# A change to a kernel

A Trainium2 kernel in Tile for eight cores. Each change is traced through the code before it is run; then its result is given, and at the end why.

## The inputs

From the reference program:

~~~python
D_MODEL = 1024
BATCH = 1
SEQ = 512
DEPTH = 2
CHUNK = 64
N_EVEN = (DEPTH + 1) // 2
N_ODD = DEPTH // 2
RMS_EPS = 1e-6
ROPE_THETA = 10000.0
DN_HEADS = 4
DN_DK = 128
DN_DV = 128
DN_CONV = 4
DN_QK = DN_HEADS * DN_DK
DN_V = DN_HEADS * DN_DV
DIFF_HEADS = 4
DIFF_HD = 64
DIFF_QK = DIFF_HEADS * 2 * DIFF_HD
DIFF_V = DIFF_HEADS * 2 * DIFF_HD
Q_BLOCK = 128
IN0_SPLITS = (3 * DN_QK if DN_QK == DN_V else 2 * DN_QK + DN_V, DN_HEADS, DN_HEADS, DN_V, DIFF_QK, DIFF_QK, DIFF_V)
IN0_WIDTH = sum(IN0_SPLITS)
MIX0_OUT = DN_V + DIFF_V
CA_HEADS = 16
CA_HD = D_MODEL // CA_HEADS
CA_LEFT_CHUNKS = 8
REL_CLIP = 256
D_FF = 2816
FFN_CONV = 3
kernel_name = "hybrid_deltanet_diffattn_chunkband_convffn"
_drawn_inputs = setup_float32
def setup_float32(seed: int = 0) -> dict:
    key = jax.random.key(0)
    ks = iter(jax.random.split(key, 40))
    def nrm(shape, scale):
        return jax.random.normal(next(ks), shape, jnp.float32) * scale
    def gain(shape):
        return 1.0 + nrm(shape, 0.02)
    dt = jnp.exp(jax.random.uniform(next(ks), (N_EVEN, DN_HEADS), jnp.float32, math.log(1e-3), math.log(1e-1)))
    return {
        "x": nrm((BATCH, SEQ, D_MODEL), 1.0),
        "even_norm_mix": gain((N_EVEN, D_MODEL)),
        "even_w_in": nrm((N_EVEN, D_MODEL, IN0_WIDTH), D_MODEL ** -0.5),
        "even_dn_conv": nrm((N_EVEN, DN_CONV, 2 * DN_QK + DN_V), DN_CONV ** -0.5),
        "even_dn_A_log": jnp.log(jax.random.uniform(next(ks), (N_EVEN, DN_HEADS), jnp.float32, 1.0, 16.0)),
        "even_dn_dt_bias": dt + jnp.log(-jnp.expm1(-dt)),
        "even_dn_norm": gain((N_EVEN, DN_DV)),
        "even_diff_lambda": nrm((N_EVEN, 4, DIFF_HD), 0.1),
        "even_diff_subln": gain((N_EVEN, 2 * DIFF_HD)),
        "even_w_out": nrm((N_EVEN, MIX0_OUT, D_MODEL), MIX0_OUT ** -0.5),
        "odd_norm_mix": gain((N_ODD, D_MODEL)),
        "odd_w_qkv": nrm((N_ODD, D_MODEL, 3 * CA_HEADS * CA_HD), D_MODEL ** -0.5),
        "odd_rel_bias": nrm((N_ODD, CA_HEADS, 2 * REL_CLIP + 1), 0.2),
        "odd_w_out": nrm((N_ODD, CA_HEADS * CA_HD, D_MODEL), (CA_HEADS * CA_HD) ** -0.5),
        "ffn_norm": gain((DEPTH, D_MODEL)),
        "ffn_w_in": nrm((DEPTH, D_MODEL, 2 * D_FF), D_MODEL ** -0.5),
        "ffn_conv_w": nrm((DEPTH, FFN_CONV, D_FF), FFN_CONV ** -0.5),
        "ffn_conv_b": nrm((DEPTH, D_FF), 0.01),
        "ffn_w_out": nrm((DEPTH, D_FF, D_MODEL), D_FF ** -0.5),
        "final_norm": gain((D_MODEL,)),
    }
def setup_float32(seed=0):
    import zlib
    import numpy as np
    out = dict(_drawn_inputs(seed))
    spreads = {}
    factors = {'even_dn_norm': 6.875,
     'even_diff_subln': 4.756,
     'odd_norm_mix': 8.0,
     'odd_rel_bias': 3.428,
     'ffn_norm': 3.089,
     'ffn_conv_b': 8.0,
     'final_norm': 2.828}
    for name, (base, spread) in spreads.items():
        noise = np.random.default_rng([zlib.crc32(name.encode()), seed]).standard_normal(out[name].shape)
        drawn = base * np.exp(spread * noise) if base else spread * noise
        out[name] = __import__('jax').numpy.asarray(drawn.astype(out[name].dtype))
    for name, factor in factors.items():
        out[name] = (out[name] * factor).astype(out[name].dtype)
    return out
def setup_inputs():
    return {k: jnp.asarray(v).astype(jnp.bfloat16) for k, v in setup_float32(0).items()}
~~~

## The kernel

This version passes the check below. Parts that the changes do not touch are left out, as marked.

~~~python
import contextlib
import math
import numpy as np
import ml_dtypes
import concourse.bass as bass
from concourse import mybir
ALLC = ("core_a", "core_b", "hbm")
F32 = mybir.dt.float32
BF = mybir.dt.bfloat16
HF = mybir.dt.float16
U16 = mybir.dt.uint16
I32 = mybir.dt.int32
# ... lines 13 to 15 left out
EPS = 1e-6
NEG = -1.0e30
GROUPS = [list(range(8))]
NP = 2
T = 512 // NP
TT = T // 128
# ... lines 22 to 36 left out
def _consts():
# ... lines 38 to 47 left out
    parts = [("ident", eye)]
    parts.append(("tri", (same & (j <= i)).astype(np.float32)))
    parts.append(("ups", (same & (j > i)).astype(np.float32)))
    parts.append(("mneg", np.where(same & (j <= i), 0.0, NEG).astype(np.float32)))
    parts.append(("d4", ((j // 4 == i // 4) & (j < i)).astype(np.float32)))
    parts.append(("s16", ((j // 16 == i // 16) & (j // 4 > i // 4)).astype(np.float32)))
# ... lines 54 to 61 left out
    return np.concatenate([a for _, a in parts], axis=1).astype(ml_dtypes.bfloat16)
# ... lines 63 to 66 left out
def kernel(tc, ins, outs):
# ... lines 68 to 71 left out
    with (
        tc.sbuf_pool(name="sb", bufs=1) as sb,
        tc.sbuf_pool(name="wk", bufs=2) as wk,
        tc.psum_pool(name="pp", bufs=8) as pp,
        contextlib.ExitStack() as ctxs,
    ):
        _body(tc, nc, ins, out, cdram, cb_np.shape[1], sb, wk, pp, ctxs)
def _body(tc, nc, ins, out, cdram, CN, sb, wk, pp, ctxs):
    V, S, G, PE = nc.vector, nc.scalar, nc.gpsimd, nc.tensor
    ET = mybir.EngineType
    ctxs.enter_context(tc.manual_schedule(engines={ET.PE, ET.DVE, ET.Activation, ET.SP}))
    z0cm = tc.sbuf_pool(name="z0", bufs=1)
# ... lines 84 to 89 stand in the diff
    rowsA = z0.tile([8, 128], BF, name="rowsA")
    S.dma_start(out=rowsA[:], in_=ins["even_norm_mix"][0].rearrange("(a p) -> a p", p=128))
# ... lines 92 to 98 stand in the diff
    wv0 = ins["even_w_in"][0].rearrange("(kt p) c -> p kt c", p=128)
    woff = pid * 128 + (pid // 4) * 1544
    W0 = [z0.tile([128, 8, 128], BF, name=f"w0_{j}") for j in range(3)]
    def load_w0(j):
# ... lines 103 to 129 stand in the diff
    SP.dma_start(out=rowsC[3:4, :], in_=ins["final_norm"][:].unsqueeze(0))
    rowsD = sb.tile([8, 352], BF, name="rowsD")
    SP.dma_start(out=rowsD[0:6, :], in_=ins["ffn_conv_w"].rearrange("l k c -> (l k) c"))
    SP.dma_start(out=rowsD[6:8, :], in_=ins["ffn_conv_b"][:, :])
    xo = sb.tile([128, 4, 128], BF, name="xo")
    SP.dma_start(out=xo[:], in_=ins["x"][0].rearrange("(t p) d -> p t d", p=128)[:, :, bass.ds(pid * 128, 128)])
    wo0 = sb.tile([128, 8, 128], BF, name="wo0")
    SP.dma_start(out=wo0[:], in_=ins["even_w_out"][0].rearrange("(kt p) c -> p kt c", p=128))
    WF, WD = [], []
    def load_ffn(l):
        w = sb.tile([128, 8, 2, 352], BF, name=f"wf{l}")
        src = ins["ffn_w_in"][l].rearrange("(kt p) c -> p kt c", p=128)
        for a in range(2):
            SP.dma_start(out=w[:, :, a, :], in_=src[:, :, bass.ds(pid * 352 + a * 2816, 352)])
        d = sb.tile([128, 3, 1024], BF, name=f"wd{l}")
        SP.dma_start(out=d[:, 0:2, :], in_=ins["ffn_w_out"][l][0:256].rearrange("(m p) c -> p m c", p=128))
        SP.dma_start(out=d[0:96, 2, :], in_=ins["ffn_w_out"][l][256:352])
# ... lines 147 to 151 left out
    for j in range(3):
        w = sb.tile([128, 8, 128], BF, name=f"w1_{j}")
        SP.dma_start(out=w[:], in_=wv1[:, :, bass.ds(pid * 128 + j * 1024, 128)])
        W1.append(w)
    scr = nc.dram_tensor("rbext", [2, 769], BF)
    SP.dma_start(out=scr[:, 256:769], in_=ins["odd_rel_bias"][0])
    for h in range(2):
        SP.dma_start(out=scr[h, 0:256].unsqueeze(1), in_=ins["odd_rel_bias"][0][h : h + 1, 0:1].to_broadcast([256, 1]))
    wo1 = sb.tile([128, 8, 128], BF, name="wo1")
    SP.dma_start(out=wo1[:], in_=ins["odd_w_out"][0].rearrange("(kt p) c -> p kt c", p=128))
    load_ffn(1)
    U = sb.tile([128, 2, 512], BF, name="U")
    for h in range(2):
        src = bass.AP(scr, h * 769 + 1, [[1, 128], [1, 512]])
        SP.dma_start(out=U[:, h, :], in_=src)
    pidc = nc.partition_id()
    ident = C("ident")
    onec = sb.tile([128, 1], BF, name="onec")
# ... lines 170 to 177 stand in the diff
    V.tensor_copy(idh[:], ident)
    def newton(v, n, scale, eps, name, pool=None, addc=None):
        a = wk.tile([128, n], F32, name=name + "a", tag="nwa")
        y = wk.tile([128, n], F32, name=name + "y", tag="nwy")
        t = wk.tile([128, n], F32, name=name + "t", tag="nwt")
        if addc is None:
            V.tensor_scalar(a[:], v, scale, eps, op0=ALU.mult, op1=ALU.add)
        else:
            V.scalar_tensor_tensor(a[:], v, scale, addc, op0=ALU.mult, op1=ALU.add)
        V.tensor_scalar(t[:].bitcast(I32), a[:].bitcast(I32), 1, None, op0=ALU.logical_shift_right)
        V.tensor_scalar(y[:].bitcast(I32), t[:].bitcast(I32), -1, 0x5F3759DF, op0=ALU.mult, op1=ALU.add)
        r = sb.tile([128, n], F32, name=name)
        for it in range(2):
            o = r if it == 1 else y
            V.tensor_tensor(t[:], y[:], y[:], op=ALU.mult)
# ... lines 193 to 198 stand in the diff
            PE.matmul(p_[:, t * 128 : (t + 1) * 128], lhsT=colt[:, t : t + 1].to_broadcast([128, 128]), rhs=idf[:], start=True, stop=True)
        S.activation(o, p_[:, 0 : n * 128], AF.Copy)
    prA = ps((128, 8), BF)
    PE.transpose(prA[:], rowsA[:], ident[0:8, 0:8])
    colA = sb.tile([128, 8], F32, name="colA")
    V.tensor_copy(colA[:], prA[:])
    ssq = z0.tile([128, 4], F32, name="ssq")
    junk = z0.tile([128, 1024], BF, name="junk")
    for t in range(3):
        S.activation(junk[:], x_sb[t][:], AF.Square, accum_out=ssq[:, t : t + 1])
    junk2 = z0.tile([128, 1024], BF, name="junk2")
    V.scalar_tensor_tensor(junk2[:], x_sb[3][:], 1.0, x_sb[3][:], op0=ALU.mult, op1=ALU.mult, accum_out=ssq[:, 3:4])
    xT = [z0.tile([128, 512], HF, name=f"xT{k}") for k in range(8)]
    xps = []
    for k in range(8):
        p_ = ps((128, 512), BF)
        for t in range(4):
            PE.transpose(p_[:, t * 128 : (t + 1) * 128], x_sb[t][:, k * 128 : (k + 1) * 128], ident)
        if k in (1, 3, 5):
# ... lines 218 to 224 stand in the diff
        p_ = ps()
        for k in range(8):
            PE.matmul(p_[:], lhsT=W0[j][:, k, :], rhs=xT[k][:], start=(k == 0), stop=(k == 7))
        return p_
    def pre_evac(j, p_, f=1.0):
        pre = z0.tile([128, 516], HF, name=f"pre{j}")
# ... lines 231 to 243 stand in the diff
    bc4 = lambda a: a.unsqueeze(1).to_broadcast([128, 4, 128])
    bc2 = lambda a: a.unsqueeze(1).to_broadcast([128, 2, 128])
    def silu2(o, z, n=512):
# ... lines 247 to 256 stand in the diff
            if gate is None:
                S.activation(on[:], po[tl], AF.Copy, scale=ro[:, tl : tl + 1])
# ... lines 259 to 295 stand in the diff
        def conv(j):
            pcv = ps()
            for a in range(4):
# ... lines 299 to 319 stand in the diff
            PE.matmul(pkk[:, sl], lhsT=kT[:, sl], rhs=kT[:, sl], start=True, stop=True)
# ... lines 321 to 331 stand in the diff
        V.reciprocal(sc[:], ssk[:])
# ... lines 333 to 338 stand in the diff
            for tl in range(2):
# ... lines 340 to 345 stand in the diff
        D4, ImD, ImDT, Nn, L16, L64 = ([z0.tile([128, 2, 128], HF, name=f"{n}{h}") for h in range(2)] for n in ("D4", "ImD", "ImDT", "Nn", "L16", "L64"))
        for h in range(2):
            for tl in range(2):
                PE.matmul(pD[h][:, tl * 128 : (tl + 1) * 128], lhsT=D4T[h][:, tl, :], rhs=idh[:], start=True, stop=True)
            S.activation(D4[h][:], v2(pD[h][:, 0:256]), AF.Copy)
            V.tensor_tensor(ImD[h][:], bc2(ident), v2(pD[h][:, 0:256]), op=ALU.add)
# ... lines 352 to 376 stand in the diff
            mm2(b[:, 0:256], D4[h], D4T[h])
            D2T[h] = ev("D2T", h, b[:, 0:256], S)
        next(fill)
        for h in range(2):
            b = ps()
            mm2(b[:, 0:256], D2T[h], ImD[h], add=ImD[h])
            mm2(b[:, 256:512], ImD[h], D2T[h], add=ImDT[h])
            XT[h] = ev("XTa", h, b[:, 256:512], V)
            X[h] = ev("Xa", h, b[:, 0:256], S)
        next(fill)
        for lv, L in enumerate((L16, L64)):
            M, MT, M2T, Y, YT = ([None] * 2 for _ in range(5))
# ... lines 389 to 394 left out
            next(fill)
            for h in range(2):
                b, b2 = ps(), ps()
                mm2(b[:, 256:512], MT[h], X[h], add=X[h])
                mm2(b[:, 0:256], M[h], MT[h])
                mm2(b2[:, 0:256], X[h], MT[h], add=XT[h])
                Y[h] = ev(f"Y{lv}", h, b[:, 256:512], V)
                M2T[h] = ev(f"M2T{lv}", h, b[:, 0:256], S)
                YT[h] = ev(f"YT{lv}", h, b2[:, 0:256], V if h else S)
            next(fill)
            for h in range(2):
                b = ps()
                mm2(b[:, 256:512], Y[h], M2T[h], add=YT[h])
                XT[h] = ev(f"XTb{lv}", h, b[:, 256:512], V)
                if lv == 0:
                    mm2(b[:, 0:256], M2T[h], Y[h], add=Y[h])
# ... lines 411 to 418 stand in the diff
                PE.matmul(bw[:, tl * 128 : (tl + 1) * 128], lhsT=tt(XT[h], tl), rhs=kbg[:, 2 * h + tl, :], start=True, stop=True)
            w.append(ev("w", h, bw[:, 0:256], S))
            bu = ps()
            for tl in range(2):
                PE.matmul(bu[:, tl * 128 : (tl + 1) * 128], lhsT=tt(XT[h], tl), rhs=vb[:, 2 * h + tl, :], start=True, stop=True)
            u.append(ev("u", h, bu[:, 0:256], V))
        for h in range(2):
            for half in range(2):
                pA = ps((128, 256))
                for tl in range(2):
                    t, o = 2 * h + tl, half * 64
                    PE.matmul(pA[:, tl * 128 : (tl + 1) * 128], lhsT=w[h][o : o + 64, tl, :], rhs=kd[o : o + 64, t, :], start=True, stop=True)
                dst = An[:, 4 * h : 4 * h + 4, :].rearrange("p (t c) m -> p c t m", c=2)[:, half]
                if half:
                    V.tensor_scalar(dst, v2(pA[:]), -1.0, None, op0=ALU.mult)
                else:
                    S.activation(dst, v2(pA[:]), AF.Copy, scale=-1.0)
            pq = ps((128, 256))
            for tl in range(2):
                PE.matmul(pq[:, tl * 128 : (tl + 1) * 128], lhsT=w[h][:, tl, :], rhs=qkT[:, 2 * h + tl, :], start=True, stop=True)
            q_ = z0.tile([128, 256], HF, name=f"Qp{h}")
            V.tensor_tensor(q_[:], qd[:, h * 256 : (h + 1) * 256], pq[:], op=ALU.subtract)
            Qp.append(q_)
        Sp = None
        ssn = z0.tile([128, 4], F32, name="ssn")
        pend = []
        for t in range(4):
            h, tl = divmod(t, 2)
            po = ps((128, 128))
            for cc in range(2):
                c, o = 2 * t + cc, cc * 64
                if c < 7:
                    pS = ps((128, 128))
                    PE.matmul(pS[:], lhsT=kd[o : o + 64, t, :], rhs=u[h][o : o + 64, tl, :], start=True, stop=(Sp is None))
                    if Sp is not None:
                        PE.matmul(pS[:], lhsT=An[:, c, :], rhs=Sp[:], start=False, stop=True)
                PE.matmul(po[o : o + 64, :], lhsT=qkT[:, t, o : o + 64], rhs=u[h][:, tl, :], start=True, stop=(Sp is None))
                if Sp is not None:
                    PE.matmul(po[o : o + 64, :], lhsT=Qp[h][:, tl * 128 + o : tl * 128 + o + 64], rhs=Sp[:], start=False, stop=True)
                if c < 7:
                    Sn = z0.tile([128, 128], HF, name=f"S{c}")
                    if Sp is None:
                        V.tensor_copy(Sn[:], pS[:])
                    else:
                        V.scalar_tensor_tensor(Sn[:], Sp[:], glb[:, c : c + 1], pS[:], op0=ALU.mult, op1=ALU.add)
                    Sp = Sn
            sq_ = wk.tile([128, 128], BF, name="sqo", tag="sqo")
            S.activation(sq_[:], po[:], AF.Square, accum_out=ssn[:, t : t + 1])
# ... lines 467 to 483 stand in the diff
        skd = z0.tile([128, 4], F32, name="skd")
        V.tensor_tensor(skd[:], cxp[:, 4:8], sc[:], op=ALU.mult)
# ... lines 486 to 504 stand in the diff
        vb = z0.tile([128, 4, 128], HF, name="vb")
# ... lines 506 to 513 stand in the diff
            PE.matmul(pqk[:, sl], lhsT=kT[:, sl], rhs=y[0][:, sl], start=True, stop=True)
# ... lines 515 to 543 stand in the diff
        def rope(j):
            pr_ = ps()
            PE.matmul(pr_[:], lhsT=C("rot"), rhs=P0[j][:, 4:516], start=True, stop=True)
            a_ = wk.tile([128, 512], F32, name="ra", tag="ra")
            b_ = wk.tile([128, 512], F32, name="rb", tag="rb")
            G.tensor_tensor(a_[:], P0[j][:, 4:516], cs[:, 0:512], op=ALU.mult)
            V.tensor_tensor(b_[:], pr_[:], cs[:, 512:1024], op=ALU.mult)
            rp[j] = z0.tile([128, 512], HF, name=f"rope{j}")
            V.tensor_tensor(rp[j][:], a_[:], b_[:], op=ALU.add)
# ... lines 553 to 555 left out
        p_ = ps()
        for t in range(4):
            for k in range(8):
                PE.matmul(p_[:, t * 128 : (t + 1) * 128], lhsT=xT[k][:, t * 128 : (t + 1) * 128], rhs=W0[2][:, k, :], start=(k == 0), stop=(k == 7))
            S.activation(vt[:, t, :], p_[:, t * 128 : (t + 1) * 128], AF.Copy, scale=r0[:, t : t + 1])
# ... lines 561 to 564 left out
        V.tensor_reduce(ls[:], lp[:], axis=AX.X, op=ALU.add)
        S.activation(ls[:], ls[:], AF.Exp)
        lam = z0.tile([128, 1], F32, name="lam")
        V.scalar_tensor_tensor(lam[:], ls[:, 0:1], LAM_INIT, ls[:, 1:2], op0=ALU.add, op1=ALU.subtract)
# ... lines 569 to 571 left out
        V.tensor_scalar(sw[:], colB[:, 13:14], 1.0 - LAM_INIT, None, op0=ALU.mult)
        sm = z0.tile([128, 2, 4], F32, name="sm")
        ssn = z0.tile([128, 4], F32, name="ssn2")
        addc = z0.tile([128, 4], F32, name="addc2")
        PM, AA, AT_, OO = {}, {}, {}, {}
        def score(t):
            L = (t + 1) * 128
            for m in range(2):
                p_ = ps()
                PE.matmul(p_[:, 0:L], lhsT=rp[0][m * 64 : m * 64 + 64, t * 128 : L], rhs=rp[1][m * 64 : m * 64 + 64, 0:L], start=True, stop=False)
                PE.matmul(p_[:, L - 128 : L], lhsT=ident, rhs=C("amask"), start=False, stop=True)
# ... lines 583 to 585 left out
                S.activation(P_[:, 0:L], p_[:, 0:L], AF.Exp, bias=nm[:], accum_out=sm[:, m, t : t + 1])
                PM[t, m] = P_
        def comb(t):
# ... lines 589 to 593 left out
            V.scalar_tensor_tensor(A[:, 0:L], PM[t, 1][:, 0:L], c_[:], PM[t, 0][:, 0:L], op0=ALU.mult, op1=ALU.add)
            AA[t] = A
            V.scalar_tensor_tensor(addc[:, t : t + 1], sm[:, 0, t : t + 1], EPS, sm[:, 0, t : t + 1], op0=ALU.mult, op1=ALU.mult)
        def trans(t):
            pt = ps((128, 512), HF)
            L = (t + 1) * 128
            for b in range(t + 1):
                PE.transpose(pt[:, b * 128 : (b + 1) * 128], AA[t][:, b * 128 : (b + 1) * 128], idh[:])
            AT_[t] = wk.tile([128, 512], HF, name="AT", tag="AT0")
            S.activation(AT_[t][:, 0:L], pt[:, 0:L], AF.Copy)
        def pv(t):
# ... lines 605 to 607 left out
            sq_ = wk.tile([128, 128], BF, name="sqo", tag="sqo")
            S.activation(sq_[:], po[:], AF.Square, accum_out=ssn[:, t : t + 1])
            OO[t] = z0.tile([128, 128], F32, name=f"oo{t}")
            V.tensor_copy(OO[t][:], po[:])
        for i in range(4 + 3):
# ... lines 613 to 618 left out
            if 0 <= i - 3 < 4:
                t = i - 3
                pv(t)
                if t % TT == TT - 1:
                    p = t // TT
                    sl = slice(p * TT, (p + 1) * TT)
                    tokens_out(p, [OO[x][:] for x in range(p * TT, (p + 1) * TT)], ssn[:, sl], addc[:, sl], None, None, sw[:], "f")
    with tc.If(pidc < 4) as cmp:
        deltanet()
    with cmp.Else():
# ... lines 629 to 657 stand in the diff
    PE.transpose(prC[:, 0:4], rowsC[:], ident[0:4, 0:4])
    for m, kc in enumerate(KC):
        PE.transpose(prC[0:kc, 4 + 8 * m : 12 + 8 * m], rowsD[:, m * 128 : m * 128 + kc], ident[0:8, 0:8])
    col = sb.tile([128, 32], F32, name="col")
    V.tensor_copy(col[:, 0:20], prC[:, 0:20])
    V.tensor_copy(col[0:96, 20:28], prC[0:96, 20:28])
    hb = sb.tile([128, 32], F32, name="hb")
    V.tensor_scalar(hb[:, 0:20], col[:, 0:20], 0.5, None, op0=ALU.mult)
    V.tensor_scalar(hb[0:96, 20:28], col[0:96, 20:28], 0.5, None, op0=ALU.mult)
    xres = []
    p_ = ps((128, 512), BF)
    for t in range(4):
        PE.transpose(p_[:, t * 128 : (t + 1) * 128], xo[:, t, :], ident)
    for p in range(NP):
        xr = sb.tile([128, T], F32, name=f"xr0_{p}")
        S.activation(xr[:], p_[:, p * T : (p + 1) * T], AF.Copy)
        xres.append(xr)
    DG = []
    for l in range(2):
        d = sb.tile([128, 9, 128], BF, name=f"fdg{l}")
        DG.append(d)
    def build_dg(l):
        for m, kc in enumerate(KC):
            for a in range(3):
                r_ = 4 + 8 * m + 3 * l + a
                V.tensor_scalar(DG[l][0:kc, 3 * m + a, :], ident[0:kc, :], col[0:kc, r_ : r_ + 1], None, op0=ALU.mult)
    build_dg(0)
    xres_ = xres
    def addx(p, lhs, key_in, key_out, gi, half):
        src = DST[key_in, p]
        p_ = ps()
        for k in range(8):
            PE.matmul(p_[:, 0:T], lhsT=lhs(k), rhs=src[:, k, :], start=(k == 0), stop=(k == 7))
        xn = z1.tile([128, T], F32, name=f"xr{key_out}_{p}", tag=f"xr{p}_{key_out in ('xb', 'xd')}")
        V.scalar_tensor_tensor(xn[:], p_[:, 0:T], half, xres_[p][:], op0=ALU.mult, op1=ALU.add)
        xres_[p] = xn
        sq = wk.tile([128, 512], BF, name="sq", tag="sq")
        S.activation(sq[:, 0:T], xn[:], AF.Square)
        xg = z1.tile([128, W], U16, name=f"xg{key_out}_{p}")
        V.tensor_scalar(xg[:, 0:T].bitcast(HF), xn[:], col[:, gi : gi + 1], None, op0=ALU.mult)
        yield
        for t in range(TT):
            PE.matmul(p_[:, T + t : T + t + 1], lhsT=sq[:, t * 128 : (t + 1) * 128], rhs=onec[:], start=True, stop=True)
        V.tensor_copy(xg[:, T:W].bitcast(F32), p_[:, T : T + TT])
        gather((key_out, p), xg)
        yield
    def rms_r(key, p):
        xa = DST[key, p]
        ms = wk.tile([128, TT], F32, name="ms", tag="ms")
        V.tensor_reduce(ms[:], xa[:].bitcast(F32)[:, :, T // 2 : T // 2 + TT].rearrange("p r t -> p t r"), axis=AX.X, op=ALU.add)
        return newton(ms[:], TT, 1.0 / 1024, EPS, f"r{key}_{p}")
    def rb_of(r, key, p):
        rb = wk.tile([128, T], F32, name=f"rbc{key}_{p}", tag="rbc")
        bcast(r, TT, rb[:])
        return rb
    def ffn(l, p, key, out_key):
        xa = DST[key, p][:].bitcast(HF)
# ... lines 715 to 718 left out
        rb = None
# ... lines 720 to 727 left out
        def conv(m, dst):
            kc = KC[m]
            for a in range(3):
                PE.matmul(dst, lhsT=DG[l][0:kc, 3 * m + a, 0:kc], rhs=gu[l][m][0:kc, 0, c0 - 2 + a : c0 - 2 + a + T], start=(a == 0), stop=(a == 2))
# ... lines 732 to 745 left out
        rb = rb_of(r, key, p)
# ... lines 747 to 796 left out
    def qkv(p):
        xa = DST["xb", p][:].bitcast(HF)
        r = rms_r("xb", p)
        p_ = ps()
# ... lines 801 to 805 left out
        rb = rb_of(r, "xb", p)
# ... lines 807 to 816 left out
    def attn(p):
# ... lines 818 to 835 left out
        def scale(i):
# ... lines 837 to 841 left out
        def trans(i):
            t, h = units[i]
            pt = ps((128, 512), HF)
# ... lines 845 to 848 left out
            S.activation(A_[:, 0:L], pt[:, 0:L], AF.Copy)
            AT_[i] = A_
        def pv(i):
# ... lines 852 to 857 left out
            if h == 1:
                tl = t - p * TT
                V.tensor_copy(o1[:, tl * 128 : (tl + 1) * 128], PO[t][:])
        for i in range(n_u + 3):
            if i < n_u:
                score(i)
            if 0 <= i - 1 < n_u:
                scale(i - 1)
# ... lines 866 to 869 left out
            if i == n_u + 2:
                gather(("ob", p), o1)
            yield
    def final(p):
        xa = DST["xd", p][:].bitcast(HF)
        r = rms_r("xd", p)
        for t in range(TT):
            p_ = ps((128, 1024), HF)
            for k in range(8):
                PE.transpose(p_[:, k * 128 : (k + 1) * 128], xa[:, k, t * 128 : (t + 1) * 128], idh[:])
            ob = wk.tile([128, 1024], BF, name="ob", tag="ob")
            V.tensor_scalar(ob[:, 0:512], p_[:, 0:512], r[:, t : t + 1], None, op0=ALU.mult)
            S.activation(ob[:, 512:1024], p_[:, 512:1024], AF.Copy, scale=r[:, t : t + 1])
            tok = p * T + t * 128
            nc.sync.dma_start(out=out[0, tok : tok + 128, :], in_=ob[:])
            yield
    def run(g, n=99):
        for _ in range(n):
            if next(g, g) is g:
                return
    def weave(a, b, na=1, nb=1):
        done = [False, False]
        while not all(done):
            for i, (g, n) in enumerate(((a, na), (b, nb))):
                for _ in range(n):
                    if next(g, g) is g:
                        done[i] = True
    wo = lambda w: lambda k: w[:, k, :]
# ... lines 898 to 903 stand in the diff
    run(fB, 5)
    run(rA, 1)
    run(fB, 1)
    run(rA)
    run(fB)
    build_dg(1)
    run(qkv(0))
    rB = addx(1, eye, "ra", "xb", 2, 0.5)
# ... lines 912 to 919 left out
    oA = addx(0, wo(wo1), "ob", "xc", 1, 1.0)
# ... lines 921 to 925 left out
    fA = ffn(1, 0, "xc", "rb")
    oB = addx(1, wo(wo1), "ob", "xc", 1, 1.0)
# ... lines 928 to 932 left out
    fB = ffn(1, 1, "xc", "rb")
    rA = addx(0, eye, "rb", "xd", 3, 0.5)
# ... lines 935 to 940 left out
    run(addx(1, eye, "rb", "xd", 3, 0.5))
    run(final(1))
~~~

## The check

Each version is built for the chip and then run in the instruction-level simulator with its race detector on. The run must end, and the outputs must be finite and agree with the reference within bounds. A version can fail by a data race, a semaphore race, a deadlock, NaN or inf, wrong values, a read of memory that it has not written, or a refusal by the build. The simulator fills memory that was never written with NaN and refuses most reads of bytes that still belong to an earlier tile. Tile gives a tile its slot at its first write; tiles of one tag take their slots in the order in which the code first writes them, while other ready work may be reordered; a deadlock over slots is found when the kernel is built. The race detector takes semaphore waits and drains, with what follows from them, as order. Queue order serves between TensorE's matmuls and transposes, except in the row-tile case below; on another engine it does not order a compute instruction's write after an earlier compute instruction's read, whatever the distance. It also counts as data races, when nothing orders them, two engines on one PSUM bank and 32-partition quadrant, reads included; two matmuls from different row tiles of one tiling mode into one bank and quadrant; and two Pool instructions in which different Q7 cores both read or both write the same 16 partitions, the cores being counted from each operand's start partition. A wait on an engine's compute instruction covers its earlier compute instructions. Most reads of SBUF or PSUM bytes last written under another tensor's name are refused, padding included.

## Change 1, to the kernel above

~~~diff
--- before.py
+++ after.py
@@ -84,6 +84,19 @@
     def ps(shape=(128, 512), dt=F32):
         return pp.tile(list(shape), dt, name="ps", tag="ps")
     SP = nc.sync
+    W = T + 2 * TT
+    DST = {}
+    for p in range(NP):
+        DST["oa", p] = sb.tile([128, 8, T], HF, name=f"agoa_{p}")
+        DST["xa", p] = sb.tile([128, 8, W], U16, name=f"agxa_{p}")
+    keys = list(DST)
+    cc = [ctxs.enter_context(contextlib.ExitStack())]
+    SEM = {}
+    def open_block(ks):
+        cc[0] = blocks.enter_context(tc.collective(replica_groups=GROUPS, shared_outs=[DST[k][:] for k in ks], sems=len(ks)))
+        SEM.update({k: cc[0].sems[i] for i, k in enumerate(ks)})
+    blocks = ctxs.enter_context(contextlib.ExitStack())
+    open_block(keys)
     z0 = z0cm.__enter__()
     cb = sb.tile([128, CN], BF, name="cb")
     S.dma_start(out=cb[:, 0:128], in_=cdram[:, 0:128])
@@ -92,7 +105,7 @@
     def C(n, a=0, b=None):
         o, w = CB[n]
         return cb[:, o + a : o + (w if b is None else b)]
-    x_sb = [z0.tile([128, 1024], BF, name=f"x{t}") for t in range(4)]
+    x_sb = [z0.tile([128, 1024], BF, name=f"x{t}", tag=f"x{t}") for t in range(4)]
     for t in range(4):
         SP.dma_start(out=x_sb[t][:], in_=ins["x"][0, t * 128 : (t + 1) * 128, :])
     pid = SP.partition_id()
@@ -103,27 +116,27 @@
         SP.dma_start(out=W0[j][:], in_=wv0[:, :, bass.ds(woff + j * 512, 128)])
     h4 = pid % 4
     load_w0(1)
+    wab = z0.tile([128, 8, 2], BF, name="wab")
+    SP.dma_start(out=wab[:, :, 0:1], in_=wv0[:, :, bass.ds(h4 + 1536, 1)])
+    SP.dma_start(out=wab[:, :, 1:2], in_=wv0[:, :, bass.ds(h4 + 1540, 1)])
     rowsB = z0.tile([14, 128], BF, name="rowsB")
     for j in (1, 0, 2):
         SP.dma_start(out=rowsB[4 * j : 4 * j + 4, :], in_=ins["even_dn_conv"][0][:, bass.ds(h4 * 128 + 512 * j, 128)])
     SP.dma_start(out=rowsB[12:13, :], in_=ins["even_dn_norm"][:, :])
     SP.dma_start(out=rowsB[13:14, :], in_=ins["even_diff_subln"][:, :])
-    wab = z0.tile([128, 8, 2], BF, name="wab")
-    SP.dma_start(out=wab[:, :, 0:1], in_=wv0[:, :, bass.ds(h4 + 1536, 1)])
-    SP.dma_start(out=wab[:, :, 1:2], in_=wv0[:, :, bass.ds(h4 + 1540, 1)])
     alog = z0.tile([128, 2], BF, name="alog")
     SP.dma_start(out=alog[:, 0:1], in_=ins["even_dn_A_log"][0:1, bass.ds(h4, 1)].to_broadcast([128, 1]))
     SP.dma_start(out=alog[:, 1:2], in_=ins["even_dn_dt_bias"][0:1, bass.ds(h4, 1)].to_broadcast([128, 1]))
     SP.dma_start(out=cb[:, 128:CN], in_=cdram[:, 128:CN])
     load_w0(0)
     load_w0(2)
+    wg = z0.tile([128, 8, 128], BF, name="w0_g")
+    SP.dma_start(out=wg[:], in_=wv0[:, :, bass.ds(h4 * 128 + 1544, 128)])
     cs = z0.tile([128, 1024], HF, name="cs")
     csd = nc.inline_tensor(_rope(), name="kcs")
     SP.dma_start(out=cs[:], in_=csd[:, :])
     lamt = z0.tile([128, 256], BF, name="lamt")
     SP.dma_start(out=lamt[:], in_=ins["even_diff_lambda"].rearrange("a b c -> a (b c)").to_broadcast([128, 256]))
-    wg = z0.tile([128, 8, 128], BF, name="w0_g")
-    SP.dma_start(out=wg[:], in_=wv0[:, :, bass.ds(h4 * 128 + 1544, 128)])
     rowsC = sb.tile([4, 128], BF, name="rowsC")
     SP.dma_start(out=rowsC[0:2, :], in_=ins["ffn_norm"][:, :])
     SP.dma_start(out=rowsC[2:3, :], in_=ins["odd_norm_mix"][:, :])
@@ -170,8 +183,15 @@
     V.memset(onec[:], 1.0)
     onef = sb.tile([128, 1], F32, name="onef")
     V.memset(onef[:], 1.0)
+    warm = sb.tile([128, 512], BF, name="warm")
+    V.memset(warm[:], 0.0)
+    def spin(n):
+        p_ = ps()
+        for _ in range(n):
+            PE.matmul(p_[:], lhsT=warm[:, 0:128], rhs=warm[:], start=True, stop=True)
     lnz = sb.tile([128, 1], F32, name="lnz")
-    S.activation(lnz[:], onef[:], AF.Ln)
+    S.activation(lnz[:], onef[:], AF.Exp)
+    spin(7)
     idf = sb.tile([128, 128], F32, name="idf")
     V.tensor_copy(idf[:], ident)
     idh = sb.tile([128, 128], HF, name="idh")
@@ -193,6 +213,23 @@
             V.scalar_tensor_tensor(t[:], t[:], -0.5, a[:], op0=ALU.mult, op1=ALU.mult)
             V.scalar_tensor_tensor(o[:], t[:], 1.5, y[:], op0=ALU.add, op1=ALU.mult)
         return r
+    def newton_g(v, n, scale, eps, name, addc=None):
+        a, y, t = (z0.tile([128, n], F32, name=name + q) for q in "ayt")
+        if addc is None:
+            G.tensor_scalar(a[:], v, scale, eps, op0=ALU.mult, op1=ALU.add)
+        else:
+            G.tensor_scalar(a[:], v, scale, None, op0=ALU.mult)
+            G.tensor_tensor(a[:], a[:], addc, op=ALU.add)
+        G.tensor_scalar(t[:].bitcast(I32), a[:].bitcast(I32), 1, None, op0=ALU.logical_shift_right)
+        G.tensor_scalar(y[:].bitcast(I32), t[:].bitcast(I32), -1, 0x5F3759DF, op0=ALU.mult, op1=ALU.add)
+        r = sb.tile([128, n], F32, name=name)
+        for it in range(2):
+            o = r if it == 1 else y
+            G.tensor_tensor(t[:], y[:], y[:], op=ALU.mult)
+            G.tensor_tensor(t[:], t[:], a[:], op=ALU.mult)
+            G.tensor_scalar(t[:], t[:], -0.5, 1.5, op0=ALU.mult, op1=ALU.add)
+            G.tensor_tensor(o[:], t[:], y[:], op=ALU.mult)
+        return r
     def bcast(colt, n, o, psum=None):
         p_ = ps()
         for t in range(n):
@@ -218,7 +255,8 @@
             S.activation(xT[k][:], p_[:], AF.Copy, scale=colA[:, k : k + 1])
         else:
             V.tensor_scalar(xT[k][:], p_[:], colA[:, k : k + 1], None, op0=ALU.mult)
-    r0 = newton(ssq[:], 4, 1.0 / 1024, EPS, "r0")
+    r0 = newton_g(ssq[:], 4, 1.0 / 1024, EPS, "r0")
+    spin(3)
     rb0 = z0.tile([128, 512], F32, name="rb0")
     P0 = {}
     def proj_fm(j):
@@ -231,13 +269,11 @@
         V.memset(pre[:, 0:4], 0.0)
         V.scalar_tensor_tensor(pre[:, 4:516], p_[:], f, rb0[:], op0=ALU.mult, op1=ALU.mult)
         P0[j] = pre
-    pk_ = proj_fm(1)
-    bcast(r0, 4, rb0[:])
-    pre_evac(1, pk_)
-    prB = ps((128, 14), BF)
-    PE.transpose(prB[:], rowsB[:], ident[0:14, 0:14])
     colB = sb.tile([128, 14], F32, name="colB")
-    V.tensor_copy(colB[:], prB[:])
+    def col_b():
+        prB = ps((128, 14), BF)
+        PE.transpose(prB[:], rowsB[:], ident[0:14, 0:14])
+        V.tensor_copy(colB[:], prB[:])
     oT = [sb.tile([128, T], HF, name=f"oT{p}") for p in range(NP)]
     v4 = lambda a: a.rearrange("p (t i) -> p t i", t=4)
     v2 = lambda a: a.rearrange("p (t i) -> p t i", t=2)
@@ -247,10 +283,14 @@
         th = wk.tile([128, 512], HF, name="th", tag="th")
         S.activation(th[:, 0:n], z, AF.Tanh, scale=0.5)
         V.scalar_tensor_tensor(o, th[:, 0:n], 1.0, z, op0=ALU.add, op1=ALU.mult)
+    pre_ro = {}
     def tokens_out(p, po, ss, addc, scal, gate, gcol, tag):
-        ro = newton(ss, TT, 1.0 / 128, EPS, f"ro{p}{tag}", addc=addc)
-        if scal is not None:
-            V.tensor_tensor(ro[:], ro[:], scal, op=ALU.mult)
+        if p in pre_ro:
+            ro = pre_ro[p]
+        else:
+            ro = newton(ss, TT, 1.0 / 128, EPS, f"ro{p}{tag}", addc=addc)
+            if scal is not None:
+                V.tensor_tensor(ro[:], ro[:], scal, op=ALU.mult)
         pt = ps((128, T), HF)
         for tl in range(TT):
             on = z0.tile([128, 128], HF, name=f"on{tag}{p}_{tl}")
@@ -259,37 +299,40 @@
             else:
                 V.scalar_tensor_tensor(on[:], po[tl], ro[:, tl : tl + 1], gate[tl], op0=ALU.mult, op1=ALU.mult)
             PE.transpose(pt[:, tl * 128 : (tl + 1) * 128], on[:], idh[:])
-        V.tensor_scalar(oT[p][:], pt[:], gcol, None, op0=ALU.mult)
+        S.activation(oT[p][:], pt[:], AF.Copy, scale=gcol)
     def deltanet():
         pab = ps((128, 4, 2))
         for t in range(4):
             for k in range(8):
                 PE.matmul(pab[:, t, :], lhsT=xT[k][:, t * 128 : (t + 1) * 128], rhs=wab[:, k, :], start=(k == 0), stop=(k == 7))
+        pk_ = proj_fm(1)
+        col_b()
+        af = z0.tile([128, 2], F32, name="af")
+        V.tensor_copy(af[:], alog[:])
         dg = z0.tile([128, 12, 128], BF, name="dg")
         for a in range(4, 8):
             V.tensor_scalar(dg[:, a, :], ident, colB[:, a : a + 1], None, op0=ALU.mult)
         for a in (0, 1, 2, 3, 8, 9, 10, 11):
             G.tensor_scalar(dg[:, a, :], ident, colB[:, a : a + 1], None, op0=ALU.mult)
-        af = z0.tile([128, 2], F32, name="af")
-        V.tensor_copy(af[:], alog[:])
-        triF = z0.tile([128, 128], F32, name="triF")
-        G.tensor_copy(triF[:], C("tri"))
-        upsF = z0.tile([128, 128], F32, name="upsF")
-        G.tensor_copy(upsF[:], C("ups"))
+        bcast(r0, 4, rb0[:])
         zz = z0.tile([128, 2, 4], F32, name="zz")
         V.tensor_tensor(zz[:, 0, :], pab[:, :, 0], r0[:], op=ALU.mult)
         V.scalar_tensor_tensor(zz[:, 1, :], pab[:, :, 1], -1.0, r0[:], op0=ALU.mult, op1=ALU.mult)
         V.tensor_scalar(zz[:, 0, :], zz[:, 0, :], af[:, 1:2], None, op0=ALU.add)
+        ea = z0.tile([128, 1], F32, name="ea")
+        S.activation(ea[:], af[:, 0:1], AF.Exp)
         ez = z0.tile([128, 2, 4], F32, name="ez")
         S.activation(ez[:], zz[:], AF.Abs)
         S.activation(ez[:], ez[:], AF.Exp, scale=-1.0)
         S.activation(ez[:], ez[:], AF.Ln, bias=1.0)
-        ea = z0.tile([128, 1], F32, name="ea")
-        S.activation(ea[:], af[:, 0:1], AF.Exp)
+        pre_evac(1, pk_)
         sp = z0.tile([128, 2, 4], F32, name="sp")
         V.scalar_tensor_tensor(sp[:], zz[:], 0.0, ez[:], op0=ALU.max, op1=ALU.add)
         g = z0.tile([128, 4], F32, name="g")
         V.tensor_scalar(g[:], sp[:, 0, :], ea[:], -1.0, op0=ALU.mult, op1=ALU.mult)
+        gh = z0.tile([128, 2, 4], HF, name="gh")
+        V.tensor_copy(gh[:, 0, :], g[:])
+        V.tensor_tensor(gh[:, 1, :], g[:], gh[:, 0, :], op=ALU.subtract)
         beta = z0.tile([128, 4], F32, name="beta")
         S.activation(beta[:], sp[:, 1, :], AF.Exp, scale=-1.0)
         y = {}
@@ -299,21 +342,26 @@
                 PE.matmul(pcv[:], lhsT=dg[:, 4 * j + a, :], rhs=P0[j][:, 1 + a : 513 + a], start=(a == 0), stop=(a == 3))
             y[j] = z0.tile([128, 512], HF, name=f"y{j}")
             return pcv
-        pq_ = proj_fm(0)
         pcv = conv(1)
         silu2(y[1][:], pcv[:])
-        pre_evac(0, pq_)
-        pG, pGm, pcol = ps(), ps(), ps((128, 8))
-        for t in range(4):
-            gB = g[:, t : t + 1].to_broadcast([128, 128])
-            PE.matmul(pGm[:, t * 128 : (t + 1) * 128], lhsT=gB, rhs=triF[:], start=True, stop=False)
+        kT = y[1]
+        pGm, pcol = ps(), ps((128, 8))
+        for t in range(4):
+            for q in range(2):
+                PE.matmul(pGm[:, t * 128 : (t + 1) * 128], lhsT=gh[:, q, t : t + 1].to_broadcast([128, 128]), rhs=C("tri"), start=(q == 0), stop=False)
             PE.matmul(pGm[:, t * 128 : (t + 1) * 128], lhsT=ident, rhs=C("mneg"), start=False, stop=True)
-            PE.matmul(pG[:, t * 128 : (t + 1) * 128], lhsT=gB, rhs=triF[:], start=True, stop=True)
-        PE.matmul(pcol[:, 0:4], lhsT=triF[:], rhs=g[:], start=True, stop=True)
-        PE.matmul(pcol[:, 4:8], lhsT=upsF[:], rhs=g[:], start=True, stop=True)
+        for a, n in ((0, "tri"), (4, "ups")):
+            for q in range(2):
+                PE.matmul(pcol[:, a : a + 4], lhsT=C(n), rhs=gh[:, q, :], start=(q == 0), stop=(q == 1))
+        ngc = z0.tile([128, 4], F32, name="ngc")
+        V.tensor_scalar(ngc[:], pcol[:, 0:4], -1.0, None, op0=ALU.mult)
         sqk = wk.tile([128, 512], BF, name="sq", tag="sq")
         S.activation(sqk[:], y[1][:], AF.Square)
-        kT = y[1]
+        DT = z0.tile([128, 4, 128], F32, name="DT", tag="x0")
+        for t in range(4):
+            S.activation(DT[:, t, :], pGm[:, t * 128 : (t + 1) * 128], AF.Exp, bias=ngc[:, t : t + 1])
+        pq_ = proj_fm(0)
+        pre_evac(0, pq_)
         pkk = ps()
         for t in range(4):
             sl = slice(t * 128, (t + 1) * 128)
@@ -321,11 +369,6 @@
         psk = ps((128, 8))
         for t in range(4):
             PE.matmul(psk[:, t : t + 1], lhsT=sqk[:, t * 128 : (t + 1) * 128], rhs=onec[:], start=True, stop=True)
-        ngc = z0.tile([128, 4], F32, name="ngc")
-        V.tensor_scalar(ngc[:], pcol[:, 0:4], -1.0, None, op0=ALU.mult)
-        DT = z0.tile([128, 4, 128], F32, name="DT")
-        for t in range(4):
-            S.activation(DT[:, t, :], pGm[:, t * 128 : (t + 1) * 128], AF.Exp, bias=ngc[:, t : t + 1])
         ssk = z0.tile([128, 4], F32, name="ssk")
         V.tensor_scalar(ssk[:], psk[:, 0:4], 4.0 * EPS, None, op0=ALU.add)
         sc = z0.tile([128, 4], F32, name="sc")
@@ -333,6 +376,10 @@
         V.tensor_tensor(sc[:], sc[:], beta[:], op=ALU.mult)
         nsc = z0.tile([128, 4], F32, name="nsc")
         V.tensor_scalar(nsc[:], sc[:], -1.0, None, op0=ALU.mult)
+        pv_ = proj_fm(2)
+        pk = ps((128, 512), HF)
+        for t in range(4):
+            PE.transpose(pk[:, t * 128 : (t + 1) * 128], kT[:, t * 128 : (t + 1) * 128], idh[:])
         NT = [z0.tile([128, 2, 128], HF, name=f"NT{h}") for h in range(2)]
         D4T = [z0.tile([128, 2, 128], HF, name=f"D4T{h}") for h in range(2)]
         for h in range(2):
@@ -340,6 +387,7 @@
                 t = 2 * h + tl
                 V.scalar_tensor_tensor(NT[h][:, tl, :], pkk[:, t * 128 : (t + 1) * 128], nsc[:, t : t + 1], DT[:, t, :], op0=ALU.mult, op1=ALU.mult)
             V.tensor_tensor(D4T[h][:], NT[h][:], bc2(C("d4")), op=ALU.mult)
+        pre_evac(2, pv_)
         cxp = z0.tile([128, 8], F32, name="cxp")
         S.activation(cxp[:], pcol[:], AF.Exp)
         pD, pN = [ps(), ps()], [ps((128, 256), HF), ps((128, 256), HF)]
@@ -352,25 +400,26 @@
             for tl in range(2):
                 PE.transpose(pN[h][:, tl * 128 : (tl + 1) * 128], NT[h][:, tl, :], idh[:])
         for h in range(2):
-            V.tensor_tensor(ImDT[h][:], bc2(ident), D4T[h][:], op=ALU.add)
-            V.tensor_tensor(L16[h][:], v2(pN[h][:]), bc2(C("s16")), op=ALU.mult)
+            G.tensor_tensor(ImDT[h][:], bc2(idh[:]), D4T[h][:], op=ALU.add)
             S.activation(Nn[h][:], v2(pN[h][:]), AF.Copy)
+        for h in range(2):
+            G.tensor_tensor(L16[h][:], Nn[h][:], bc2(C("s16")), op=ALU.mult)
+        for h in range(2):
             G.tensor_tensor(L64[h][:], Nn[h][:], bc2(C("s64")), op=ALU.mult)
         tt = lambda a, tl: a[:, tl, :]
-        pv_ = [None]
         def mm2(dst, lhs, rhs, add=None):
             for tl in range(2):
                 PE.matmul(dst[:, tl * 128 : (tl + 1) * 128], lhsT=tt(lhs, tl), rhs=tt(rhs, tl), start=True, stop=(add is None))
                 if add is not None:
                     PE.matmul(dst[:, tl * 128 : (tl + 1) * 128], lhsT=idh[:], rhs=tt(add, tl), start=False, stop=True)
         def ev(name, h, src, eng):
-            o = z0.tile([128, 2, 128], HF, name=f"{name}{h}")
+            o = z0.tile([128, 2, 128], HF, name=f"{name}{h}", tag=f"{name.rstrip('01')}{h}")
             if eng is V:
                 V.tensor_copy(o[:], v2(src))
             else:
                 S.activation(o[:], v2(src), AF.Copy)
             return o
-        fill = iter(fillers(conv, y, sc, ssk, cxp, DT, pG))
+        fill = iter(fillers(conv, y, sc, ssk, cxp, DT, gh, pk))
         D2T, X, XT = [None] * 2, [None] * 2, [None] * 2
         for h in range(2):
             b = ps()
@@ -411,8 +460,8 @@
                     X[h] = ev(f"Xb{lv}", h, b[:, 0:256], S)
             next(fill)
         F = next(fill)
-        kbg, kd, vb, qkT, qd, glb, gate, addc, sc0 = F
-        u, w, An, Qp = [], [], z0.tile([128, 8, 128], HF, name="An"), []
+        kbg, kd, vb, qkT, qd, glb, gate, addc, sc0, late = F
+        u, w, An, Qp = [], [], z0.tile([128, 8, 128], HF, name="An", tag="x1"), []
         for h in range(2):
             bw = ps()
             for tl in range(2):
@@ -467,17 +516,26 @@
             og = z0.tile([128, 128], F32, name=f"og{t}")
             S.activation(og[:], po[:], AF.Copy)
             pend.append(og[:])
+            if t == 0:
+                late()
+            if t == 1:
+                ro = newton_g(ssn[:, 0:TT], TT, 1.0 / 128, EPS, "rog", addc=addc[:, 0:TT])
+                G.tensor_tensor(ro[:], ro[:], sc0[:, 0:TT], op=ALU.mult)
+                pre_ro[0] = ro
             if t == 3:
                 for p in range(NP):
                     sl = slice(p * TT, (p + 1) * TT)
                     tokens_out(p, pend[p * TT : (p + 1) * TT], ssn[:, sl], addc[:, sl], sc0[:, sl], [gate[:, p * TT + i, :] for i in range(TT)], colB[:, 12:13], "d")
-    def fillers(conv, y, sc, ssk, cxp, DT, pG):
+    def fillers(conv, y, sc, ssk, cxp, DT, gh, pk):
         kT = y[1]
-        pk = ps((128, 512), HF)
-        for t in range(4):
-            PE.transpose(pk[:, t * 128 : (t + 1) * 128], kT[:, t * 128 : (t + 1) * 128], idh[:])
-        pv_ = proj_fm(2)
-        pre_evac(2, pv_)
+        pG = ps()
+        for t in range(4):
+            for q in range(2):
+                PE.matmul(pG[:, t * 128 : (t + 1) * 128], lhsT=gh[:, q, t : t + 1].to_broadcast([128, 128]), rhs=C("tri"), start=(q == 0), stop=(q == 1))
+        glb = z0.tile([128, 8], F32, name="glb")
+        S.activation(glb[:], pG[:].rearrange("p (c i) -> p c i", i=64)[:, :, 63], AF.Exp)
+        eg = z0.tile([128, 512], HF, name="eg")
+        S.activation(eg[:], pG[:], AF.Exp)
         yield
         pcv = conv(0)
         silu2(y[0][:], pcv[:])
@@ -486,19 +544,23 @@
         kbg = z0.tile([128, 4, 128], HF, name="kbg")
         kd = z0.tile([128, 4, 128], HF, name="kd")
         yield
+        pcv = conv(2)
+        silu2(y[2][:], pcv[:])
+        rk = newton_g(ssk[:], 4, 1.0, 0.0, "rk")
+        G.tensor_tensor(rk[:], rk[:], ssk[:], op=ALU.mult)
+        yield
         for t in range(4):
             S.activation(kbg[:, t, :], pk[:, t * 128 : (t + 1) * 128], AF.Copy, scale=cxp[:, t : t + 1])
             V.tensor_scalar(kd[:, t, :], pk[:, t * 128 : (t + 1) * 128], skd[:, t : t + 1], None, op0=ALU.mult)
-        pcv = conv(2)
-        silu2(y[2][:], pcv[:])
-        yield
-        rk = newton(ssk[:], 4, 1.0, 0.0, "rk")
-        V.tensor_tensor(rk[:], rk[:], ssk[:], op=ALU.mult)
-        glb = z0.tile([128, 8], F32, name="glb")
-        S.activation(glb[:], pG[:].rearrange("p (c i) -> p c i", i=64)[:, :, 63], AF.Exp)
-        eg = z0.tile([128, 512], HF, name="eg")
-        S.activation(eg[:], pG[:], AF.Exp)
-        yield
+        r0h = z0.tile([128, 4], F32, name="r0h")
+        G.tensor_scalar(r0h[:], r0[:], 0.5, None, op0=ALU.mult)
+        pgt = ps()
+        def gp(t):
+            for k in range(8):
+                PE.matmul(pgt[:, t * 128 : (t + 1) * 128], lhsT=xT[k][:, t * 128 : (t + 1) * 128], rhs=wg[:, k, :], start=(k == 0), stop=(k == 7))
+        gp(0)
+        yield
+        gp(1)
         pvt = ps((128, 512), HF)
         for t in range(4):
             PE.transpose(pvt[:, t * 128 : (t + 1) * 128], y[2][:, t * 128 : (t + 1) * 128], idh[:])
@@ -506,8 +568,9 @@
         for t in range(4):
             S.activation(vb[:, t, :], pvt[:, t * 128 : (t + 1) * 128], AF.Copy, scale=rk[:, t : t + 1])
         qd = z0.tile([128, 512], HF, name="qd")
-        V.tensor_tensor(qd[:], y[0][:], eg[:], op=ALU.mult)
-        yield
+        G.tensor_tensor(qd[:], y[0][:], eg[:], op=ALU.mult)
+        yield
+        gp(2)
         pqk = ps()
         for t in range(4):
             sl = slice(t * 128, (t + 1) * 128)
@@ -515,29 +578,30 @@
         qkT = z0.tile([128, 4, 128], HF, name="qkT")
         for t in range(4):
             V.scalar_tensor_tensor(qkT[:, t, :], pqk[:, t * 128 : (t + 1) * 128], sc[:, t : t + 1], DT[:, t, :], op0=ALU.mult, op1=ALU.mult)
+        yield
+        gp(3)
         sqq = wk.tile([128, 512], BF, name="sq", tag="sq")
-        S.activation(sqq[:], y[0][:], AF.Square)
-        yield
-        r0h = z0.tile([128, 4], F32, name="r0h")
-        V.tensor_scalar(r0h[:], r0[:], 0.5, None, op0=ALU.mult)
-        pgt = ps()
-        for t in range(4):
-            for k in range(8):
-                PE.matmul(pgt[:, t * 128 : (t + 1) * 128], lhsT=xT[k][:, t * 128 : (t + 1) * 128], rhs=wg[:, k, :], start=(k == 0), stop=(k == 7))
+        G.tensor_tensor(sqq[:], y[0][:], y[0][:], op=ALU.mult)
+        yield
+        yield
         thg = z0.tile([128, 4, 128], HF, name="thg")
-        for t in range(4):
-            S.activation(thg[:, t, :], pgt[:, t * 128 : (t + 1) * 128], AF.Tanh, scale=r0h[:, t : t + 1])
-        yield
-        gate = z0.tile([128, 4, 128], F32, name="gate")
-        V.scalar_tensor_tensor(gate[:], thg[:], 1.0, v4(pgt[:]), op0=ALU.add, op1=ALU.mult)
-        psq = ps((128, 8))
-        for t in range(4):
-            PE.matmul(psq[:, t : t + 1], lhsT=sqq[:, t * 128 : (t + 1) * 128], rhs=onec[:], start=True, stop=True)
+        gate = z0.tile([128, 4, 128], F32, name="gate", tag="x2")
         addc = z0.tile([128, 4], F32, name="addc")
-        V.tensor_scalar(addc[:], psq[:, 0:4], 512.0 * EPS, 2048.0 * EPS * EPS, op0=ALU.mult, op1=ALU.add)
-        yield
-        yield kbg, kd, vb, qkT, qd, glb, gate, addc, r0h
+        def late():
+            psq = ps((128, 8))
+            for t in range(4):
+                PE.matmul(psq[:, t : t + 1], lhsT=sqq[:, t * 128 : (t + 1) * 128], rhs=onec[:], start=True, stop=True)
+            V.tensor_scalar(addc[:], psq[:, 0:4], 512.0 * EPS, 2048.0 * EPS * EPS, op0=ALU.mult, op1=ALU.add)
+            for t in range(4):
+                S.activation(thg[:, t, :], pgt[:, t * 128 : (t + 1) * 128], AF.Tanh, scale=r0h[:, t : t + 1])
+            V.scalar_tensor_tensor(gate[:], thg[:], 1.0, v4(pgt[:]), op0=ALU.add, op1=ALU.mult)
+        yield kbg, kd, vb, qkT, qd, glb, gate, addc, r0h, late
     def diff():
+        pre_ro.clear()
+        pk_ = proj_fm(1)
+        bcast(r0, 4, rb0[:])
+        pre_evac(1, pk_)
+        col_b()
         pq_ = proj_fm(0)
         pre_evac(0, pq_, 0.125)
         rp = {}
@@ -629,29 +693,25 @@
         diff()
     z0cm.__exit__(None, None, None)
     z1 = ctxs.enter_context(tc.sbuf_pool(name="z1", bufs=1, reuse_waits="tile"))
-    W = T + 2 * TT
-    DST = {}
-    for nm_ in ("oa", "ob", "ra", "rb"):
+    for nm_ in ("ob", "ra", "rb"):
         for p in range(NP):
             DST[nm_, p] = z1.tile([128, 8, T], HF, name=f"ag{nm_}_{p}")
-    for nm_ in ("xa", "xb", "xc", "xd"):
+    for nm_ in ("xb", "xc", "xd"):
         for p in range(NP):
             DST[nm_, p] = z1.tile([128, 8, W], U16, name=f"ag{nm_}_{p}")
-    keys = list(DST)
+    keys2 = [k for k in DST if k not in keys]
     gu = [[z1.tile([128, 2, 516], HF, name=f"gu{l}_{m}") for m in range(3)] for l in range(2)]
     for l in range(2):
         for m in range(3):
             V.memset(gu[l][m][:, 0, 0:4], 0.0)
-    cc = ctxs.enter_context(tc.collective(replica_groups=GROUPS, shared_outs=[DST[k][:] for k in keys], sems=len(keys)))
-    SEM = {k: cc.sems[i] for i, k in enumerate(keys)}
     def gather(key, src):
         d = DST[key]
-        inc = cc.remote_dma_broadcast_einops(d[:], src[:], remote_sem=SEM[key], repeat="R p f -> S p R f")
-        cc.wait_inc(SEM[key], inc, acquire=[d[:]])
+        inc = cc[0].remote_dma_broadcast_einops(d[:], src[:], remote_sem=SEM[key], repeat="R p f -> S p R f")
+        cc[0].wait_inc(SEM[key], inc, acquire=[d[:]])
     def a2a(key, src):
         d = DST[key]
-        inc = cc.remote_dma_broadcast_einops(d[:], src[:], remote_sem=SEM[key], rearrange="R p S f -> S p R f")
-        cc.wait_inc(SEM[key], inc, acquire=[d[:]])
+        inc = cc[0].remote_dma_broadcast_einops(d[:], src[:], remote_sem=SEM[key], rearrange="R p S f -> S p R f")
+        cc[0].wait_inc(SEM[key], inc, acquire=[d[:]])
     for p in range(NP):
         gather(("oa", p), oT[p])
     prC = ps((128, 32), BF)
@@ -898,6 +958,8 @@
     eye = lambda k: idh[:]
     run(addx(0, wo(wo0), "oa", "xa", 0, 1.0))
     run(addx(1, wo(wo0), "oa", "xa", 0, 1.0))
+    blocks.close()
+    open_block(keys2)
     run(ffn(0, 0, "xa", "ra"))
     fB = ffn(0, 1, "xa", "ra")
     rA = addx(0, eye, "ra", "xb", 2, 0.5)
~~~

### Trace

1. The diff hunk by hunk.
- Start of `_body`: `DST` tiles `oa`, `xa` move to pool `sb`; `open_block(keys)` opens a first collective with four semaphores.
- `x_sb` gets tags `x0`..`x3`; DMA loads are reordered.
- `warm` and `spin` add dead matmuls on PSUM tag `ps`; `lnz` uses Exp.
- `newton_g` does the inverse square root on Pool, with `z0` scratch.
- The first projection, `bcast` and `col_b` move into both branches.
- `tokens_out` gets `pre_ro` and evacuates on ScalarE.
- `deltanet`: `gh` replaces `triF`/`upsF`; `DT`, `An`, `gate` share tags `x0`, `x1`, `x2`; `ev` gets tags; `ImDT`, `L16`, `qd`, `sqq` go to Pool.
- `fillers` is re-cut, with `late` run inside the scan.
- `z1` keeps twelve shared outputs in a second block, opened after `blocks.close()`.

2. Is the generator still in step with its callers? The printed `next(fill)` calls are one after `D2T`, one after `XT`/`X`, three per level for two levels, then `F = next(fill)`: 1 + 1 + 6 + 1 = 9. The new yields fall after `eg`, `kd`, the `rk` product, `gp(0)`, `qd`, `qkT`, `sqq`, then a bare one, then the tuple: 9. The tuple has ten members and the unpacking has ten names.

3. Can eight `ps` slots deadlock, with PE, DVE and ScalarE in program order? Live ranges run from first write to last read. `pab`, `pk_`, then `prB` or the `bcast` tile: 3. After `zz` and `pre_evac` both long ones are free. `pGm`, `pcol`: 2. `pcol`, `pkk`, `psk`: 3. `pcol`, `pkk`, `pv_`, `pk`: 4. After `cxp` only `pk` stays; with `pD`, `pN` that makes 5. In fill 1, `pG` ends at `eg` before `conv(0)`. `pk` ends in fill 4, where `pgt` starts. A level trip has `b`, `b2` for two heads, 4, plus `pgt`: 5; `pvt` or `pqk` adds one. In the scan, `pgt`, `po`, `pS` and `psq` are at most 4. The unprinted lines 389 to 394 sit in a loop with at least two slots to spare beside these. Every closing reader, `S.activation(thg[...], pgt...)` in `late` included, precedes the ninth claim.

4. Do groups in one bank spoil each other? `gp(t)` puts four groups into one bank, each `start=(k == 0)`. The Trainium skill's page on PSUM says a `first_mm` clears the bits of the whole bank but no data. Each group of eight ends before the next starts, so finished columns keep their sums. `pGm` runs q=0 start, q=1, then `mneg` with stop, per column block; `pcol` runs q=0 start, then q=1 with stop, per column block. The matmuls other fills place between them go to other tiles, hence other banks.

5. Do the shared tags lose live data? `x0` holds 1024 × 2 = 2048 bytes; `DT` 4·128·4 = 2048; `An` 8·128·2 = 2048; `gate` 2048. The last readers of `x_sb` are the Square passes and the transposes, all ahead of the branch. `ev` tags: `Y0` and `Y1` strip to `Y`, so head 0 uses tag `Y0` in both levels. `Y` of level 0 is last read by `mm2(b[:, 0:256], M2T[h], Y[h], add=Y[h])`, before level 1 writes its own. `XTb` of level 0 is last read by level 1's `add=XT[h]`, and only then does level 1 write `XTb`. Head 1 has tag `Y1`, separate from head 0's. After the levels `XT[h]` is the newest tile, so no later line names a displaced one.

6. Is each Pool operand legal? `ssq`, `ssk`, `ssn`, `addc`, `sc0`, `Nn`, `D4T`, `y[0]`, `eg`, `idh` are SBUF tiles; `L16` now reads `Nn`, not `pN`. So no Pool instruction touches PSUM. All start at partition 0, so each core keeps its own 16 partitions. The bit trick runs as int32 `logical_shift_right`, then `-1` and `0x5F3759DF`. Whether Pool takes that shift in `tensor_scalar` the Trainium skill does not say; this stays open. fp32 rounding of the magic constant moves the seed by a tiny relative amount, which two iterations absorb. The new order `(t·-0.5 + 1.5)·y` equals the old formula, and `a = v·scale + addc` equals the old fused form.

7. Is anything read before it is written? `colB` and `rb0` first receive data inside a branch. In `deltanet`, `col_b()` precedes `dg`, and `bcast` precedes `pre_evac(1, pk_)`; `diff` calls `bcast`, `pre_evac`, `col_b` before the printed use `colB[:, 13:14]`. `gate` is handed out unwritten, but `late()` at t=0 writes it and `tokens_out` reads it at t=3. `addc` is written at t=0 and read on Pool at t=1. `sqq` stays in tag `sq` with two slots; only `sqk` precedes it there. `pre_ro[0]` is used for p=0 only, and `pre_ro.clear()` keeps `diff` off it.

8. Do the numbers survive the fp16 split? `gh` holds `g` and its residual, so the pair leaves roughly 2^-22 relative error plus a subnormal floor near 6e-8. The factors of `tri` and `ups` are 0 or 1, and PSUM sums in fp32. The fp16-by-bf16 pairing already stands in `rope`: `lhsT=C("rot"), rhs=P0[j]`. `ngc` comes from the same sums, so the exponent in `DT` stays consistent. `sqq` in bf16 is what it was before.

9. Do the two collective blocks order their traffic? Block 1 has keys `oa`, `xa`, four semaphores. Both `run(addx(...))` calls run to their end, so both `xa` gathers and their `wait_inc(..., acquire=[d[:]])` are traced before `blocks.close()`. `open_block(keys2)` binds fresh `cc[0].sems` for the twelve other keys, and all later gathers use those. `ffn(0, 0, "xa", ...)` only reads `xa`, in `sb`, after its acquire. `deltanet`'s loop variable `cc` is local to that function. At the end `z1`, entered after `blocks`, leaves before the second block does; no printed line reads its tiles then. How the block's exit treats them is not shown.

10. Do `spin` and the space sum hold? `spin` writes `warm` products that nobody reads; `V.memset(warm[:], 0.0)` fills the operand first, and PE ordering covers rewrites of one bank. The shared tiles add 2·(4096 + 4160) = 16512 bytes during `z0` and `warm` 1024; the tags of step 5 and the dropped `triF`, `upsF` give back about 12 to 13 KiB. The full total cannot be formed, since CN and several tiles are unprinted.

11. Weighing: no fault follows from a printed line. The riskiest new accesses are the retagged tiles and the late `pgt` read; the level order of `ev` and `late()` at t=0 close them. The open points are the int32 shift on Pool and the exit order of the second block. The forecast is that the version passes.

Verdict before the run: it passes the check (chance of passing: 68 in 100).

### Result

The version was refused by the build.

~~~text
AssertionError: tensor_scalar on nc.gpsimd: op0=logical_shift_right and op1=bypass must each be one of bypass, add, subtract, mult, max, min, is_equal, is_gt, is_ge, is_le, is_lt, the Pool engine's TENSOR_SCALAR op set (neuron-cc: NCC_IXCG966 "Instruction engine check failed (Pool)"; a bit-vector op pair is a Vector-engine-only form there, NCC_IBIR766). not_equal and the bit-vector ops run on nc.vector.tensor_scalar; divide, pow, mod and abs_max on neither engine's tensor_scalar
~~~

## Trying a fix

Step 6 left open whether Pool takes the shift in `newton_g`. The message settles it: op0=logical_shift_right lies outside Pool's set, while op1=bypass, from the `None`, is inside it. The shift moves to VectorE, as in `newton`; every other `G.tensor_scalar` printed uses mult or add, and so stays on Pool.

~~~diff
--- before.py
+++ after.py
@@ -221,5 +221,5 @@
             G.tensor_scalar(a[:], v, scale, None, op0=ALU.mult)
             G.tensor_tensor(a[:], a[:], addc, op=ALU.add)
-        G.tensor_scalar(t[:].bitcast(I32), a[:].bitcast(I32), 1, None, op0=ALU.logical_shift_right)
+        V.tensor_scalar(t[:].bitcast(I32), a[:].bitcast(I32), 1, None, op0=ALU.logical_shift_right)
         G.tensor_scalar(y[:].bitcast(I32), t[:].bitcast(I32), -1, 0x5F3759DF, op0=ALU.mult, op1=ALU.add)
         r = sb.tile([128, n], F32, name=name)
~~~

The refused op now has the engine and the form that `newton` already uses. VectorE waits for Pool's `a`, and Pool for VectorE's `t`; neither wait closes a cycle, because `a` rests only on earlier lines. No tile and no PSUM slot is added. The build stopped early, so the space total, the collective blocks and the retagged tiles are still untested and carry most of the risk. Chance of passing: 64 in 100.

The patched version passed the check.

The run confirms that the shift was the only line refused and that the `-1` and `0x5F3759DF` line may stay on Pool; the patched version was not run on a chip. The patch cures the fault. It gives up one Pool instruction per `newton_g` call and adds a crossing from Pool to VectorE and back. In VectorE's fixed program order, its later instructions stand behind that wait. No other printed place needs mending.

## Why change 1 failed

The deciding rule comes from the build's message: on Pool each op of a `tensor_scalar` must come from that engine's own short set of arithmetic and comparison ops, and a bit-vector op belongs to VectorE. Before the change the inverse square root was computed by `newton` alone, whose shift is issued on `V`; that choice of engine protected the kernel.

On a chip. The build refuses this version, so no program exists and nothing reaches a chip.

The trace in hindsight. Step 6 reached the line but did not settle it, and step 11 weighed it wrongly. Step 6 asked whether Pool takes the int32 shift in `tensor_scalar` and left that open. Step 11 named it as an open point, yet ranked the retagged tiles and the late `pgt` read as the riskiest accesses and still forecast a pass.

The printed code gave the warning: `newton_g` copies the shift line from `newton` with only `V` changed to `G`. The Pool compute lines printed in the passing kernel use `mult` and `tensor_copy`, so none of them vouched for a shift. The Trainium skill's page on Vector scalar operands describes exact logical shifts in a raw-bit mode of that engine. That the shift needs such a mode is a ground for doubt about another engine, not the rule itself, which the message supplies.

The patched version passed, so the retagged tiles, the slots of `ps` and the two collective blocks hold under the check, as steps 3, 5 and 9 argued. Step 3 only misnames a closing reader: `pgt` is last read by the `gate` line on VectorE, `V.scalar_tensor_tensor(gate[:], thg[:], 1.0, v4(pgt[:]), ...)`, directly after the `thg` activations in `late`, and the slot count stays the same.

To carry over. When arithmetic is moved from VectorE to Pool, check every op of each `tensor_scalar` against Pool's own set: a bit-vector op such as `logical_shift_right` is refused there though VectorE takes the same line.
